# A change to a kernel

A Trainium2 kernel in raw Bass. Each change is traced through the code before it is run; then its result is given, and at the end why.

## The inputs

From the reference program:

~~~python
D_MODEL = 1024
BATCH = 1
SEQ = 512
DEPTH = 1
DEC_BATCH = 8
DEC_SEQ = 1
PAST_LEN = 4096
PAGE_SIZE = 128
D_MIX = D_MODEL
D_SSM = D_MIX // 2
D_GMLP = D_MIX - D_SSM
SSM_GROUP = 16
N_SSM_GROUPS = D_SSM // SSM_GROUP
SSM_STATE = 64
CHUNK = 128
N_GMLP_HEADS = 4
GMLP_HEAD = D_GMLP // N_GMLP_HEADS
N_EXPERT_GROUPS = 4
EXPERTS_PER_GROUP = 8
N_EXPERTS = N_EXPERT_GROUPS * EXPERTS_PER_GROUP
TOP_K_INNER = 2
D_EXPERT = D_MODEL // 2
D_IN = 2 * D_SSM + 2 * D_GMLP
EPS = 1e-6
DT_MIN = 1e-3
DT_MAX = 1e-1
kernel_name = 'hymba_s5_gmlp_hmoe_step'
~~~

The reference program's inputs, by name, type and shape:

~~~text
x_prompt: float32 [1, 512, 1024]
x_sample: float32 [8, 1, 1024]
state_ssm_re: float32 [1, 8, 32, 64]
state_ssm_im: float32 [1, 8, 32, 64]
norm1_g: float32 [1, 1024]
w_in: float32 [1, 1024, 2048]
lam_re: float32 [1, 32, 64]
lam_im: float32 [1, 32, 64]
log_dt: float32 [1, 32]
ssm_b_re: float32 [1, 32, 64, 16]
ssm_b_im: float32 [1, 32, 64, 16]
ssm_c_re: float32 [1, 32, 16, 64]
ssm_c_im: float32 [1, 32, 16, 64]
ssm_d: float32 [1, 32, 16]
gmlp_norm_g: float32 [1, 4, 128]
gmlp_w_s: float32 [1, 4, 128, 128]
gmlp_b_s: float32 [1, 4, 128]
out_norm_ssm_g: float32 [1, 512]
out_norm_gmlp_g: float32 [1, 512]
w_out: float32 [1, 1024, 1024]
norm2_g: float32 [1, 1024]
w_router_group: float32 [1, 1024, 4]
b_router_group: float32 [1, 4]
w_router_expert: float32 [1, 1024, 32]
b_router_expert: float32 [1, 32]
w_gate: float32 [1, 32, 1024, 512]
w_up: float32 [1, 32, 1024, 512]
w_down: float32 [1, 32, 512, 1024]
final_norm_g: float32 [1024]
~~~

## The kernel

This version passes the check below. Parts that the changes do not touch are left out, as marked.

~~~python
import itertools
import math
from contextlib import ExitStack
import concourse.bass as bass
from concourse import mybir
D = 1024
DS = 512
NP_, NS = 512, 8
NTOK = NP_ + NS
NT = 5
ROWS = [128, 128, 128, 128, NS]
KD = D // 128
NQ, NST = 16, 128
T = 4
# ... lines 15 to 18 left out
HALF = NTOK // 2
NH = 4
NG, EPG, NE = 4, 8, 32
DE = 512
# ... lines 23 to 28 stand in the diff
EMPTY = 2048
ROW = DE + 4
TWO_PI = 2.0 * math.pi
TWO_PI_IN, PI_IN = 6.283185, 3.1415925
# ... lines 33 to 37 left out
def build(nc, a, o):
# ... lines 39 to 41 left out
    with ctx:
        def sb(name, shape, dt=f32):
            return ctx.enter_context(nc.sbuf_tensor(name, shape, dt))
        def sem(name):
# ... lines 46 to 54 stand in the diff
            return front_c[:, at:at + n].rearrange(f"p ({' '.join(names)}) -> p {' '.join(names)}",
                                                   **dict(zip(names, shape)))
        def at_word(at, *shape):
            n = math.prod(shape)
            v = mem[:, at:at + n]
            names = "abcde"[:len(shape)]
            if len(shape) == 1:
                return v
            return v.rearrange(f"p ({' '.join(names)}) -> p {' '.join(names)}",
                               **dict(zip(names, shape)))
        def view(at, *shape):
            return at_word(ARENA + at, *shape)
# ... lines 67 to 109 left out
        part = cut(2848, NS, NQ)
        vsq_s = [at_word(24192 + 128 * h, 128) for h in range(3)] + [cut(2720, 128)]
# ... lines 112 to 115 left out
        Dc = pk[0:32, 72:88]
        h0T = pk[:, 88:344].rearrange("p (r n q) -> p r n q", r=2, n=NS)
        vsT = sc[:, 8:10, :].rearrange("p a q -> p (a q)").rearrange("p (h n) -> p h n", h=NH)
        tsm = [cut(0, 2, 512)[0:NS], cut(2048, 2, 512)[0:NS]]
# ... lines 120 to 135 stand in the diff
        fx = tiny[:, 66:71]
        epsc = tiny[:, 71:72]
        halfpi = tiny[:, 72:73]
        half_ss, half_mean, second = (tiny[:, 74 + k:75 + k] for k in range(3))
        row_base = tiny[:, 77:78]
        root_of = tiny[:, 78:80]
        g2 = tiny[:, 84:92]
        st = sb("st", [128, 64])
# ... lines 144 to 156 stand in the diff
        tbl = small(0, NE, 2).bitcast(i32)
        tblx = small(64, NX + 1, 2).bitcast(i32)
        ig = small(100, 2).bitcast(i32)
        isc = small(102, 2).bitcast(i32)
# ... lines 161 to 166 left out
        Wp, Wq, Wr, Wm = (small(226 + 10 * k, NT, 2) for k in range(4))
        thr = small(270, 8)
        one32 = small(278, NE)
        ex = small(310, NT, NG + 1)
# ... lines 171 to 191 stand in the diff
        iof = iot[:, 0:NE]
        xb = sb("xb", [1, NE + 1], i32)
        zeros = at_word(46656, D)
        ylast = y_kept[64:128]
        picks = small(376, NP_ + 32)
        tokens = cut(0, NTOK)[64:128]
        x2_root = tiny[:, 0:20].rearrange("p (t w) -> p t w", w=4)
        of_last = small(1016, 2, NT, 2, 2)
# ... lines 200 to 213 stand in the diff
        dve_step, act_step, pool_step = sem("dve_step"), sem("act_step"), sem("pool_step")
        ms_rdy, xg_rdy, dt_rdy, ang_rdy, trig_rdy, rms_rdy, diag_rdy, rs_ps, hn_rdy = map(
            sem, "ms_rdy xg_rdy dt_rdy ang_rdy trig_rdy rms_rdy diag_rdy rs_ps hn_rdy".split())
        vb_ps, vbp_ps, vb_ev, z4_rdy, vbs_sum = map(
            sem, "vb_ps vbp_ps vb_ev z4_rdy vbs_sum".split())
        ptst_rdy, qt_rdy, turn_rdy, rot_rdy = map(sem, "ptst_rdy qt_rdy turn_rdy rot_rdy".split())
        xa_ps, ua_copied, ub_copied, pt_ps, pt_copied, m_ps, m_copied, v_ps, v_used = map(
            sem, "xa_ps ua_copied ub_copied pt_ps pt_copied m_ps m_copied v_ps v_used".split())
        ga_ps, sig_ev, gr, vbn, dec_rdy, dec_used, h_rdy, h0_rdy, hout_rdy = map(
            sem, "ga_ps sig_ev gr vbn dec_rdy dec_used h_rdy h0_rdy hout_rdy".split())
        s_ps, s_ev, ub_ps, u_ev, yb_rdy, sqb_rdy, sumb_ps, rtb_rdy, mixb_rdy = map(
            sem, "s_ps s_ev ub_ps u_ev yb_rdy sqb_rdy sumb_ps rtb_rdy mixb_rdy".split())
        y_ps, y_ev, ya_rdy, sqa_rdy, suma_ps, rta_rdy, mixa_rdy = map(
            sem, "y_ps y_ev ya_rdy sqa_rdy suma_ps rta_rdy mixa_rdy".split())
        o_ps, o_ev, o_sc = sem("o_ps"), sem("o_ev"), sem("o_sc")
        wo_used = sem("wo_used")
        n2sq, n2rt, rest_in, x2T_ps, x2T_ev, lg_ps, lg_ev, wr_rdy, rt_rdy = map(
            sem, "n2sq n2rt rest_in x2T_ps x2T_ev lg_ps lg_ev wr_rdy rt_rdy".split())
        ex_in, ex_out, oh_rdy, pre_ps, tot_ps, slot_rdy, tbl_ps, tbl_rdy = map(
            sem, "ex_in ex_out oh_rdy pre_ps tot_ps slot_rdy tbl_ps tbl_rdy".split())
        iota_rdy, vals_rdy, xslot_rdy, xtbl_ps, xtbl_rdy = map(
            sem, "iota_rdy vals_rdy xslot_rdy xtbl_ps xtbl_rdy".split())
        gu_half, ig_rdy, is_rdy, gu_part = map(sem, "gu_half ig_rdy is_rdy gu_part".split())
        xx_ig, xx_in, xx_T, xx_Tev, xx_gu, xx_sg, xx_h, xx_hT, xx_hTev, xx_dn, xx_y, xx_out = map(
            sem, ("xx_ig xx_in xx_T xx_Tev xx_gu xx_sg xx_h xx_hT xx_hTev xx_dn xx_y xx_out").split())
        xg_in = [sem(f"xg_in{u}") for u in range(2)]
        y_out = [sem(f"y_out{u}") for u in range(2)]
        xgT_ps, xgT_ev, gu_ps, sg_rdy, h_done, hT_ps, hT_ev, dn_ps, y_cp = map(
            sem, "xgT_ps xgT_ev gu_ps sg_rdy h_done hT_ps hT_ev dn_ps y_cp".split())
        y_in = [sem(f"y_in{t}") for t in range(NT)]
        x2_out, root_out, zero_out, tokens_rdy, cw3_rdy, cw_ps, picks_rdy, rest_out, y_last = map(
            sem, "x2_out root_out zero_out tokens_rdy cw3_rdy cw_ps picks_rdy rest_out y_last".split())
        f_acc, f_ps, f_sum, f_sq, f_rt, f_done, f_out = map(sem, "f_acc f_ps f_sum f_sq f_rt f_done f_out".split())
        block = ctx.enter_context(nc.Block())
        w_gu = a["w_gu"]
        w_dn = a["w_down"]
        ORDER = (0, 4, 1, 2, 3)
        LAST_PS = [psA[:, 0:2, :], psA[:, 2:4, :], psB[:, 0:2, :], psA[:, 0:2, :], psB[:, 2, 0:D // 4]]
# ... lines 252 to 266 stand in the diff
            return ring[:, s, :].rearrange("p (k n) -> p k n", k=KD)
        def as4(s):
            return ring[:, s, :].rearrange("p (k n) -> p k n", k=4)
        def by_pair(ps):
            return ps[:, :, :].rearrange("p a (b c) -> p (a b) c", c=256)
# ... lines 272 to 274 left out
        def u_copy(ql, e, half):
            ps = (psA, psB)[half]
            src = ps[32 * ql:32 * ql + 32, :, 0:256].rearrange("p (m h) (b j) -> p j m h b", h=2, j=T)[:, 3 - e]
            dst = U[32 * e:32 * e + 32, :, NS:NS + NB].rearrange("p (x l) (h b) -> p l x h b", l=4, h=2)[:, ql, 2 * half:2 * half + 2]
            return dst, src
        U_SAMPLE = {3: 0, 0: NS + NB}
        def u_sample(ql, e, half):
            at, ps = U_SAMPLE[e], (psA, psB)[half]
            src = ps[32 * ql:32 * ql + 32, :, 256:256 + NS].rearrange("p (m h) n -> p h m n", h=2)[:, 1]
# ... lines 284 to 294 left out
        def _(sp):
            def unit(s, src):
                sp.dma_start(src[0], src[1]).then_inc(w_full[s], 16)
            for k in range(KD):
                sp.dma_start(xTg[:, k, :], a["x_T"][k]).then_inc(in_k[IN_GROUP[k]], 16)
                sp.dma_start(as8(6)[:, k, :], a["w_vb"][k]).then_inc(in_k[IN_GROUP[k]], 16)
# ... lines 301 to 316 left out
            sp.dma_start(y2_d[0:1024, :].rearrange("(a p) n -> p a n", p=128), zeros.unsqueeze(1).to_broadcast([128, 8, D])).then_inc(zero_out, 16)
            sp.dma_start(y2_d[1024:2 * NTOK, :], zeros[0:2 * NTOK - 1024]).then_inc(zero_out, 16)
            sp.wait_ge(ub_ps, 4)
            unit(7, (ring[:, 7, :], a["w_out"][0]))
            def load(q):
                e, j = UNITS[q]
                s = q % NSLOT
                unit(s, (ring[:, s, :], w_dn[e] if j == 2 else w_gu[2 * e + j]))
            def load_blocks(q, k0, k1):
                e, j = UNITS[q]
                s = q % NSLOT
                words = slice(2 * DE * k0, 2 * DE * k1)
                unit(s, (ring[:, s, words], (w_dn[e] if j == 2 else w_gu[2 * e + j])[:, words]))
# ... lines 330 to 335 left out
            def store_x2(n):
                t = ORDER[n]
                sp.wait_ge(o_ev, n + 1)
                sp.dma_start(x2_rows(t)[:, :, 0:DE], x2[0:ROWS[t], t, :].rearrange("p (h n) -> p h n", h=2)).then_inc(x2_out, 16)
            sp.wait_ge(s_ev, NH)
            sp.dma_start(g2, a["norm2_g"]).then_inc(rest_in, 16)
            sp.dma_start(brb[:, 0:NG], a["b_router_group"].to_broadcast([128, NG])).then_inc(rest_in, 16)
            sp.dma_start(brb[:, NG:], a["b_router_expert"].to_broadcast([128, NE])).then_inc(rest_in, 16)
# ... lines 344 to 360 left out
            load(6)
            load_blocks(10, 1, 3)
            sp.wait_ge(o_ev, NT)
            sp.dma_start(x2_rows(3)[:, 0, 0:DE], x2[:, 3, 0:DE]).then_inc(x2_out, 16)
            sp.wait_ge(o_ps, NT + 1)
            load_blocks(7, 0, 2)
            sp.wait_ge(o_ev, NT + 1)
# ... lines 368 to 403 stand in the diff
            sp.wait_ge(tokens_rdy, 3)
            for k in range(4):
                at = slice(32 * k, 32 * k + NS)
                sp.dma_start(gfq[at], a["final_norm_g"][WQ * k:WQ * k + WQ].unsqueeze(0).to_broadcast([NS, WQ])).then_inc(rest_in, 16)
                sp.dma_start(xq[at], x2_d[2 * NP_:2 * NTOK, WQ * (k % 2):WQ * (k % 2) + WQ].rearrange("(r h) n -> r h n", h=2)[:, k // 2]).then_inc(y_in[4], 16)
            sp.wait_ge(rest_out, 1)
            def residual(t):
                sp.dma_start(x2f[0:ROWS[t], t, :].rearrange("p (h n) -> p h n", h=2), x2_rows(t)[:, :, 0:DE]).then_inc(y_in[t], 16)
# ... lines 412 to 416 left out
            for t in range(4):
                if t >= 2:
                    residual(t)
                for c in range(2):
                    r0 = c * NTOK + t * 128
                    sp.dma_start(yin[0:ROWS[t], 2 * t + c, :], y2_d[r0:r0 + ROWS[t], :]).then_inc(y_in[t], 16)
            for q in range(4):
                for c in range(2):
                    sp.dma_start((yq0, yq1)[c][32 * q:32 * q + NS], y2_d[c * NTOK + NP_:c * NTOK + NTOK, WQ * q:WQ * q + WQ]).then_inc(y_in[4], 16)
            for t in range(4):
                sp.wait_ge(f_done, t + 1 if t < 3 else NT)
                sp.dma_start(o[0][0, t * 128:(t + 1) * 128, :], x2f[:, t, :]).then_inc(f_out, 16)
            sp.wait_ge(f_out, 16 * 8)
        @block.scalar
        def _(act):
# ... lines 432 to 443 left out
            def scale_x(k):
                act.wait_ge(in_k[IN_GROUP[k]], 32 * IN_GROUP.count(IN_GROUP[k]))
                A(xTg[:, k, :], xTg[:, k, :], ACT.Copy, scale=g1[:, k:k + 1]).then_inc(xg_rdy, 1)
# ... lines 447 to 455 left out
            A(pw[:, 4], pw[:, 1], ACT.Sin, scale=PI_IN).then_inc(trig_rdy, 1)
# ... lines 457 to 462 left out
            A(st[:, 8:13], st[:, 0:5], ACT.Sqrt, scale=1.0 / D, bias=epsc[:, :]).then_inc(rms_rdy, 1)
            act.wait_ge(diag_rdy, 1)
            for t in range(4):
                act.wait_ge(vb_ps, t + 1)
                A(vb[:, t, :], psA[:, t, :], ACT.Gelu, scale=st[:, 16 + t:17 + t]).then_inc(vb_ev, 1)
# ... lines 468 to 484 left out
            A(st[:, 24:44], st[:, 24:44], ACT.Sqrt, scale=1.0 / 128, bias=epsc[:, :]).then_inc(gr, 1)
# ... lines 486 to 497 left out
            A(r1, r1, ACT.Sin, scale=-TWO_PI_IN, bias=halfpi[:, :]).then_inc(rot_rdy, 1)
# ... lines 499 to 542 left out
            def root_of_sums(ready):
                A(rrow.rearrange("p (a n) -> p a n", a=2), psA[:, 0:2, 0:HALF], ACT.Sqrt, scale=1.0 / DS, bias=epsc[:, :]).then_inc(ready, 1)
# ... lines 545 to 556 left out
            def square(n, t):
# ... lines 558 to 561 left out
                A(ss[0:r, 1, t:t + 1], ss[0:r, 0, t:t + 1], ACT.Sqrt, scale=1.0 / D, bias=epsc[0:r, :]).then_inc(n2rt, 1)
            def store_root(n, t):
                r = ROWS[t]
                act.wait_ge(rt_rdy, n + 1 if n < NT - 1 else NT + 1)
                act.dma_start(x2_rows(t)[:, :, DE:ROW], x2_root[0:r, t:t + 1, :].to_broadcast([r, 2, 4])).then_inc(root_out, 16)
            def x2T_copy(n, t):
                act.wait_ge(x2T_ps, n + 1)
                r = ROWS[t]
                if t < 4:
                    A(hn2T[:, :, 0:r], own[t].rearrange("p a (b n) -> p (a b) n", n=128), ACT.Copy).then_inc(x2T_ev, 1)
                else:
                    A(hn2T_s, own[t][:, 0, 0:KD * NS].rearrange("p (k n) -> p k n", k=KD), ACT.Copy).then_inc(x2T_ev, 1)
# ... lines 574 to 587 left out
            for h in range(2):
                act.wait_ge(x2T_ps, NT + h)
                A(hn2T[:, 4 * h:4 * h + 4, :], own[3][:, h, :].rearrange("p (b n) -> p b n", n=128), ACT.Copy).then_inc(x2T_ev, 1)
# ... lines 591 to 593 left out
            A(ss[:, 1, 3:4], ss[:, 0, 3:4], ACT.Sqrt, scale=1.0 / D, bias=half_mean).then_inc(n2rt, 1)
# ... lines 595 to 598 left out
            def further(x0, x1, other):
                with act.If(x0 < x1), act.Fori(x0, x1) as x:
                    act.wait_ge(xx_gu, x + 1)
                    A(xsg[64:128], other[0:64, 1, :], ACT.Silu, scale=xxg[0:64, DE:DE + 1]).then_inc(xx_sg, 1)
                    act.wait_ge(xx_hT, x + 1)
                    A(xhT, other[:, 2, 0:256].rearrange("p (k c) -> p k c", k=4), ACT.Copy).then_inc(xx_hTev, 1)
                    act.wait_ge(xx_dn, x + 1)
                    A(xyst, other[:, 0, :], ACT.Copy).then_inc(xx_y, 1)
            def tile_step(s, i, u, before=True):
                ps, other = (psA, psB)[u], (psA, psB)[1 - u]
                x0 = act.value_load(xb[0:1, bass.ds(s, 1)], min_val=0, max_val=NX)
# ... lines 610 to 622 stand in the diff
            tile_step(0, 0, 0, before=False)
            act.wait_ge(picks_rdy, 1)
            tile_step(1, 0, 1)
# ... lines 626 to 628 left out
                tile_step(i * 2 + 2, i, 0)
            tile_step(NE - 3, NE // 2 - 2, 1)
            tail(NE - 3, NE // 2 - 2, 1)
# ... lines 632 to 646 stand in the diff
            act.wait_ge(dn_ps, NE)
            act.wait_ge(picks_rdy, 1)
            for h in range(2):
                A(ylast[:, 512 * h:512 * h + 512], psB[64 * h:64 * h + 64, 3, :], ACT.Copy).then_inc(y_last, 1)
            def root_of_sum(t, total):
                A(halves(yin[:, 2 * t, :]), total, ACT.Square, accum_out=fx[:, t:t + 1]).then_inc(f_sq, 1)
                act.wait_ge(f_sq, t + 1 if t == 0 else t + 2)
                A(ss[:, 2, t:t + 1], fx[:, t:t + 1], ACT.Sqrt, scale=1.0 / D, bias=epsc[:, :]).then_inc(f_rt, 1)
# ... lines 655 to 657 left out
            A(yq0, xq, ACT.Square, accum_out=sumq).then_inc(f_sq, 1)
# ... lines 659 to 662 left out
            A(rootq, ROW_SUMS, ACT.Sqrt, scale=1.0 / D, bias=epsc[:, :]).then_inc(f_rt, 1)
# ... lines 664 to 666 left out
            for q in range(4):
                act.dma_start(o[1].rearrange("b l d -> (b l) d")[:, WQ * q:WQ * q + WQ], xq[32 * q:32 * q + NS]).then_inc(f_out, 16)
        @block.vector
        def _(dve):
# ... lines 671 to 949 left out
            def place(n, t):
                r = ROWS[t]
                dve.wait_ge(pre_ps, (2, 2, 4, 4, 5)[n])
                before = psA[0:r, 1, 32 * n:32 * n + NE].unsqueeze(1).to_broadcast([r, 2, NE])
                link(tt(pr[0:r], oh12[0:r, t], before, ALU.mult))
                link(V.tensor_reduce(Wp[0:r, t, :], pr[0:r], AX.X, ALU.add))
                tt(row_oh[0:r, t], rank_at[0:r].unsqueeze(1).to_broadcast([r, 2, C]),
                   Wp[0:r, t, :].unsqueeze(2).to_broadcast([r, 2, C]), ALU.is_equal).then_inc(slot_rdy, 1)
# ... lines 958 to 980 left out
            def add_half(h):
                dve.wait_ge(o_ps, NT + h)
                half = x2[:, 3, 512 * h:512 * h + 512]
                tt(half, own[3][:, h, :], half, ALU.add).then_inc(o_ev, 1)
# ... lines 985 to 988 left out
            V.tensor_scalar(half_mean, half_ss, 1.0 / D, EPS, ALU.mult, ALU.add).then_inc(rt_rdy, 1)
# ... lines 990 to 1005 left out
            tt(ex[:, :, NG], m8[:, :, 1], m8[:, :, 0], ALU.subtract).then_inc(ex_in, 1)
# ... lines 1007 to 1029 left out
            link(tt(xoh, iot[:, 0:NX + 1].unsqueeze(1).to_broadcast([128, 2 * NT, NX + 1]),
                    tile.unsqueeze(2).to_broadcast([128, 2 * NT, NX + 1]), ALU.is_equal))
            tt(xentry, xoh.unsqueeze(3).to_broadcast([128, 2 * NT, NX + 1, 2]),
               vals.rearrange("p t j w -> p (t j) w").unsqueeze(2).to_broadcast([128, 2 * NT, NX + 1, 2]), ALU.mult).then_inc(xslot_rdy, 1)
            def gated_by(out, silu, up, root):
                return V.scalar_tensor_tensor(out, up, root, silu, ALU.mult, ALU.mult)
            def turned_rows(out, ps):
# ... lines 1037 to 1046 stand in the diff
                turned_rows(xxgT, ps[:, 0, :]).then_inc(xx_Tev, 1)
            def further(x0, x1, ps, other, turned=False):
                with dve.If(x0 < x1), dve.Fori(x0, x1) as x:
                    if not turned:
                        further_xT(x, ps)
                    dve.wait_ge(xx_sg, x + 1)
                    gated_by(xhh[0:64], xsg[64:128], other[64:128, 1, :], xxg[64:128, DE:DE + 1]).then_inc(xx_h, 1)
                    if turned:
                        with dve.If(x + 1 < x1):
                            further_xT(x + 1, ps)
            def tile_step(s, u, early=False):
                ps, other = (psA, psB)[u], (psA, psB)[1 - u]
                x0 = dve.value_load(xb[0:1, bass.ds(s, 1)], min_val=0, max_val=NX)
# ... lines 1060 to 1068 stand in the diff
            dve.wait_ge(xtbl_ps, 1)
            rows_of(tblx, psA[:, 3, 128:512], NX + 1).then_inc(xtbl_rdy, 1)
            dve.wait_ge(xtbl_rdy, 1)
            dve.wait_ge(ex_out, 1)
            link(V.tensor_reduce(R(1), ex[:, :, 0:NG], AX.X, ALU.add))
            link(V.reciprocal(R(2), R(1)))
            link(V.tensor_scalar(R(3), ex[:, :, NG], 1.0, None, ALU.add))
            link(V.reciprocal(R(3), R(3)))
            link(tt(cw[:, 0, :], R(3), R(2), ALU.mult))
            link(tt(cw[:, 1, :], cw[:, 0, :], ex[:, :, NG], ALU.mult))
# ... lines 1079 to 1090 left out
            dve.wait_ge(tokens_rdy, 1)
# ... lines 1092 to 1100 left out
            dve.wait_ge(tokens_rdy, 2)
            V.tensor_reduce(same_row, ident[:, :].rearrange("p (q r) -> p r q", q=4), AX.X, ALU.add)
            for q in range(4):
                ins = V.tensor_copy(cwq[32 * q:32 * q + NS], cw[0:NS, :, 4])
            ins.then_inc(picks_rdy, 1)
            with dve.Fori(1, NE // 2 - 2) as i:
# ... lines 1107 to 1126 stand in the diff
                        link(ins)
                ins.then_inc(f_acc, 1)
            for t in range(4):
                add_rows(t)
            def add_kept(t, count):
                dve.wait_ge(f_ps, count)
                dve.wait_ge(f_acc, t + 1)
                total = halves(x2f[:, t, :]) if t < 4 else xq
                tt(total, total, LAST_PS[t], ALU.add).then_inc(f_sum, 1)
            def scaled(t, count):
                dve.wait_ge(f_rt, count)
                link(V.reciprocal(ss[:, 3, t:t + 1], ss[:, 2, t:t + 1]))
                V.scalar_tensor_tensor(halves(x2f[:, t, :]), LAST_PS[t] if t in IN_PSUM else halves(x2f[:, t, :]), ss[:, 3, t:t + 1],
                                       halves(gfb), ALU.mult, ALU.mult).then_inc(f_done, 1)
# ... lines 1141 to 1151 left out
            V.scalar_tensor_tensor(xq, xq, scaleq, gfq, ALU.mult, ALU.mult).then_inc(f_done, 1)
            scaled(3, 5)
        @block.gpsimd
        def _(pool):
            G = nc.gpsimd
# ... lines 1157 to 1166 left out
            G.iota(idx, [[1, NB]], base=0, channel_multiplier=0, allow_small_or_imprecise_dtypes=True).then_inc(consts, 1)
            G.memset(ones_m, 1.0)
            G.memset(dec, 0.0)
            G.memset(QT, 0.0).then_inc(consts, 1)
# ... lines 1171 to 1173 left out
            G.memset(U[:, :, NS + NB:UC], 0.0).then_inc(consts, 1)
            pool.wait_ge(mid_in, 64)
            G.affine_select(out=WT, in_=WT, compare_op=ALU.is_ge, fill=0.0, base=0,
                            pattern=[[0, NH], [1, 128]], channel_multiplier=-1).then_inc(ws_masked, 1)
# ... lines 1178 to 1181 left out
            G.iota(iot, [[1, C]], base=0, channel_multiplier=0, allow_small_or_imprecise_dtypes=True).then_inc(iota_rdy, 1)
# ... lines 1183 to 1192 left out
            G.memset(H[:, :, :, NS:NS + 1], 0.0).then_inc(h0_rdy, 1)
            pool.wait_ge(s_ev, NH)
            G.memset(zeros, 0.0).then_inc(consts, 1)
            pool.wait_ge(st_out, 16 * 5)
            pool.wait_ge(rta_rdy, 1)
            at = rank_at.rearrange("p (g k i) -> p g k i", g=2, k=16)
            G.iota(at[:, :, :, 0], [[32, 2], [1, 16]], base=0, channel_multiplier=0, allow_small_or_imprecise_dtypes=True)
            G.iota(at[:, :, :, 1], [[32, 2], [-1, 16]], base=31, channel_multiplier=0, allow_small_or_imprecise_dtypes=True)
            for j in range(2):
                ins = G.iota(rowid[:, :, j], [[128, NT]], base=j * NTOK - EMPTY, channel_multiplier=1,
                             allow_small_or_imprecise_dtypes=True)
# ... lines 1204 to 1215 left out
            def wait_before(signal, count):
                count = count if isinstance(count, int) else pool.to_reg(count)
                pool.wait_ge(tbl_rdy, 1)
                pool.wait_ge(signal, count)
            def fetch_first(s):
                gather(xg[:, s, :], tbl[:, s, 0:1]).then_inc(xg_in[s], 16)
            def fetch(s, u):
                G.tensor_copy(ig[:, u:u + 1], tbl[:, bass.ds(s, 1), 0]).then_inc(ig_rdy, 1)
                wait_before(ig_rdy, s - 1)
                gather(xg[:, u, :], ig[:, u:u + 1]).then_inc(xg_in[u], 16)
            def store(s, n_stored, u):
                stored(pool, n_stored, u)
                G.tensor_copy(isc[:, u:u + 1], tbl[:, bass.ds(s, 1), 1]).then_inc(is_rdy, 1)
                wait_before(y_cp, s + 1)
                pool.wait_ge(is_rdy, s + 1)
                scatter(yst[:, u, :], isc[:, u:u + 1]).then_inc(y_out[u], 16)
            def fetch_further(x):
# ... lines 1233 to 1235 left out
                G.tensor_copy(igx[:, :], tblx[:, bass.ds(x, 1), :].rearrange("c t w -> c (t w)")).then_inc(xx_ig, 1)
                wait_before(xx_ig, x + 1)
                gather(xxg, igx[:, 0:1]).then_inc(xx_in, 16)
# ... lines 1239 to 1244 left out
            def tile_step(s, i, u, before=True):
                pool.wait_ge(xgT_ev, s + 1)
                fetch(s + 2, u)
                x0, x1, x_next = (pool.value_load(xb[0:1, bass.ds(s + k, 1)], min_val=0, max_val=NX) for k in range(3))
                further(x0, x1)
                with pool.If(x1 < x_next):
                    fetch_further(x1)
                if before:
# ... lines 1253 to 1266 stand in the diff
            G.memset(picks[:, NTOK:NP_ + 32], 0.0)
            G.memset(cwq, 0.0).then_inc(tokens_rdy, 1)
            tile_step(2, 0, 0)
            with pool.Fori(1, NE // 2 - 2) as i:
# ... lines 1271 to 1278 stand in the diff
            with pool.If(x1 < x2_):
                fetch_further(x1)
            further(x1, x2_)
            G.memset(tiny[:, 25:26], 0.0).then_inc(rest_out, 1)
            with pool.If(x2_ > 0):
                wait_before(xx_out, x2_ * 16)
            G.memset(igx[:, 0:1], 0).then_inc(rest_out, 1)
        @block.tensor
        def _(pe):
            def mm(out, lhsT, rhs, start, stop):
                return nc.tensor.matmul(out, lhsT, rhs, start=start, stop=stop, skip_group_check=True)
# ... lines 1290 to 1298 left out
            for k in range(KD):
                pe.wait_ge(xg_rdy, k + 1)
                if k == 7:
# ... lines 1302 to 1305 left out
                    mm(psB[:, 1, 0:NS], ones_m[0:NS], diag[0:NS, 4, 0:NS], True, True).then_inc(rs_ps, 1)
# ... lines 1307 to 1322 left out
            pe.wait_ge(w_full[7], 16)
            for m in range(4):
                if m < 2:
                    pe.wait_ge(vb_ev, 2 * m + 2)
                if m == 2:
                    pe.wait_ge(hn_rdy, KD + 1)
                if m == 3:
                    pe.wait_ge(z4_rdy, 1)
                to_T((psA, psB)[m // 2], 2 * (m % 2), as8(7), m, BLOCKS, hn_rdy if m == 0 else None).then_inc(xa_ps, 1)
# ... lines 1332 to 1364 left out
            pe.wait_ge(w_full[6], 16)
            for m in range(4):
# ... lines 1367 to 1371 left out
                to_T(psA, 2 * (m % 2), as8(6), m, EVEN).then_inc(ga_ps, 1)
# ... lines 1373 to 1431 left out
            def logits_half(h):
# ... lines 1433 to 1435 left out
                if h:
                    ins.then_inc(lg_ps, 1)
# ... lines 1438 to 1445 left out
            def logits(n, t):
# ... lines 1447 to 1450 left out
                ins.then_inc(lg_ps, 1)
            def count_before(n, t):
# ... lines 1453 to 1458 left out
                mm(out, trib[0:r, 0:r], ohb[0:r, t, :], n == 0, True).then_inc(pre_ps, 1)
            pe.wait_ge(w_full[6], 32)
# ... lines 1461 to 1466 left out
            pe.wait_ge(w_full[7], 48)
# ... lines 1468 to 1514 left out
            def further_table():
                pe.wait_ge(xslot_rdy, 2)
                for n, (t, j) in enumerate(itertools.product(range(NT), range(2))):
                    r = ROWS[t]
                    for g in range(2):
                        ins = mm(psA[C * g:C * g + C, 3, 128:128 + 2 * (NX + 1)], row_oh[0:r, t, j, :],
                                 xentry[0:r, 2 * t + j].rearrange("p x w -> p (x w)"), n == 0, n == 2 * NT - 1)
                ins.then_inc(xtbl_ps, 1)
            def x_T(out, x):
                for j in range(4):
                    ins = tr(out[:, 128 * j:128 * j + 128], x[:, 128 * j:128 * j + 128])
                return ins
            def gate_up(out, xT, e, half=None, halfway=None):
# ... lines 1528 to 1539 stand in the diff
                        ins.then_inc(gu_part, 1)
                return ins
            def h_T(out, h):
                for k in range(4):
# ... lines 1544 to 1554 stand in the diff
                pe.wait_ge(slot_rdy, 1)
                pe.wait_ge(signal, count)
            def turn_further(x, ps):
                wait_before(xx_in, (x + 1) * 16)
                x_T(ps[:, 0, :], xxg).then_inc(xx_T, 1)
            def used_further(n):
                wait_before(xx_y, n)
            def further(x0, x1, ps, other, e, n_xT=0, n_h=0, turned=False):
                with pe.If(x0 < x1), pe.Fori(x0, x1) as x:
# ... lines 1564 to 1566 left out
                    if n_h:
                        pe.wait_ge(h_done, n_h)
                    gate_up(other[:, 1, :], xxgT, e).then_inc(xx_gu, 1)
# ... lines 1570 to 1572 left out
                    h_T(other[:, 2, :], xhh[0:64]).then_inc(xx_hT, 1)
                    pe.wait_ge(xx_hTev, x + 1)
                    if n_xT:
                        pe.wait_ge(xgT_ev, n_xT)
                    down(other[:, 0, :], xhT, e).then_inc(xx_dn, 1)
                    if turned:
                        with pe.If(x + 1 < x1):
                            used_further(x + 1)
                            turn_further(x + 1, ps)
                    else:
                        used_further(x + 1)
            def turn_rows(s):
                wait_before(xg_in[s % 2], (s // 2 + 1) * 16)
                x_T((psA, psB)[s % 2][:, 0, :], xg[:, s % 2, :]).then_inc(xgT_ps, 1)
            def bound(k):
                return pe.value_load(xb[0:1, k:k + 1], min_val=0, max_val=NX)
            def tile_step(s, x0, x1, before=True, halfway=None):
                u = s % 2
# ... lines 1591 to 1605 stand in the diff
            x0, x1 = bound(0), bound(1)
            keep_busy(5)
            pe.wait_ge(xg_in[0], 16)
            x_T(psA[:, 0, :], xg[:, 0, :]).then_inc(xgT_ps, 1)
            further_table()
            x0, x1 = tile_step(0, x0, x1, before=False, halfway=lambda: turn_rows(1))
            def last_weights():
                pe.wait_ge(cw3_rdy, 1)
                for n, (t, j) in enumerate(itertools.product(range(NT), range(2))):
                    r = ROWS[t]
                    ins = mm(psB[0:C, 3, 0:8], row_oh[0:r, t, j, :], cw3[0:r, t, j].rearrange("p e w -> p (e w)"), n == 0, n == 2 * NT - 1)
                ins.then_inc(cw_ps, 1)
            x0, x1 = tile_step(1, x0, x1, halfway=last_weights)
            pe.wait_ge(picks_rdy, 1)
# ... lines 1620 to 1649 stand in the diff
                        pe.wait_ge(y_last, 3 + h)
                    ins = mm(LAST_PS[t][:, h, :], picks[:, 128 * t:128 * t + 128], y_kept[:, 512 * h:512 * h + 512], t not in IN_PSUM, True)
                ins.then_inc(f_ps, 1)
            pe.wait_ge(tokens_rdy, 2)
            pe.wait_ge(picks_rdy, 2)
            def rest(t):
                pe.wait_ge(f_acc, t + 1)
                for h in range(2):
                    mm(LAST_PS[t][:, h, :], ident[:, :], x2f[:, t, 512 * h:512 * h + 512], True, False)
# ... lines 1659 to 1724 left out
~~~

## The check

Each version is built for the chip and then run in the instruction-level simulator with its race detector on. The run must end, and the outputs must be finite and agree with the reference within bounds. A version can fail by a data race, a semaphore race, a deadlock, NaN or inf, wrong values, a read of memory that it has not written, or a refusal by the build. The simulator fills memory that was never written with NaN and refuses most reads of bytes that still belong to an earlier tile.

## Change 1, to the kernel above

~~~diff
--- before.py
+++ after.py
@@ -23,6 +23,7 @@
 C = 64
 NX = 2 * NTOK // C
 NSLOT, UNIT = 11, 4096
+NHALF, HALF_UNIT, NFULL = 23, 2048, 12
 FRONT_SLOTS = 6
 ARENA = FRONT_SLOTS * UNIT
 EPS = 1e-6
@@ -46,9 +47,9 @@
             return ctx.enter_context(nc.semaphore(name))
         x2_d = nc.dram_tensor("x2_d", (2 * NTOK, ROW), f32, kind="Internal").ap()
         y2_d = nc.dram_tensor("y2_d", (2 * NTOK, D), f32, kind="Internal").ap()
-        mem = sb("mem", [128, ARENA + 24928])
+        mem = sb("mem", [128, ARENA + 24928 + 3072])
         ring = mem[:, 0:NSLOT * UNIT].rearrange("p (s n) -> p s n", n=UNIT)
-        front_c = sb("front_c", [128, 3072])
+        front_c = mem[:, ARENA + 24928:ARENA + 24928 + 3072]
         def cut(at, *shape):
             n = math.prod(shape)
             names = "abcde"[:len(shape)]
@@ -120,16 +121,17 @@
         hn2T = cut(1024, KD, 128)
         squared = [cut(0, D), cut(2048, D)]
         x2 = view(12288, NT, D)
-        xg = at_word(45056, 2, ROW)
-        hT = at_word(47116, 2, 4, C)
-        yst = cut(0, 2, DE)
-        gated = cut(1024, 2, DE)
-        xgT = cut(2048, 2, KD, C)
+        xg = at_word(47104, 2, ROW)
+        hT = at_word(48136, 4, C)
+        yst = at_word(49500, 2, DE)
+        gated = at_word(50524, DE)
+        xgT = at_word(51036, KD, C)
         sg, hh = gated, gated
-        gfb = at_word(0, D)
-        y_kept = at_word(D, D)
-        x2f = at_word(8 * UNIT, 4, D)
-        yin = at_word(9 * UNIT, 8, D)
+        gfb = at_word(8 * HALF_UNIT, D)
+        y_kept = at_word(8 * HALF_UNIT + D, D)
+        xgT_last = at_word(9 * HALF_UNIT + D, KD, C)
+        x2f = at_word(10 * HALF_UNIT, 4, D)
+        yin = at_word(12 * HALF_UNIT, 8, D)
         ident = sb("ident", [128, 128])
         tiny = sb("tiny", [128, 96])
         ss = tiny[:, 34:66].rearrange("p (a n) -> p a n", a=4)
@@ -144,13 +146,13 @@
         def early(at, *shape):
             return view(22368 + at, *shape)
         def small(at, *shape):
-            return view(23808 + at, *shape)
+            return view(23828 + at, *shape)
         def as_bf16(v):
             return v.bitcast(bf16)
-        LG = early(0, NT, 36)
+        LG = early(1256, NT, 36)
         hn2T_s = early(1080, KD, NS)
-        s4 = early(180, 3, NG)
-        s32 = early(192, 5, NE)
+        s4 = at_word(46144, 3, NG)
+        s32 = at_word(46160, 5, NE)
         wr = early(400, KD, 36)
         entry = as_bf16(early(688, NT * 2 * NE)).rearrange("p (t j e w) -> p t j e w", t=NT, j=2, e=NE)
         pr = early(1008, 2, NE)
@@ -171,21 +173,21 @@
         row_oh = as_bf16(small(376, NT * C)).rearrange("p (t j c) -> p t j c", t=NT, j=2)
         oh12 = small(696, NT, 2, NE)
         brb = small(336, 36)
-        xxg = at_word(46088, ROW)
+        xxg = at_word(51548, ROW)
         xyst = xxg[:, 0:DE]
-        xxgT = at_word(46604, KD, C)
-        xsg = at_word(46604, DE)
-        xhT = at_word(47628, 4, C)
+        xxgT = at_word(52064, KD, C)
+        xsg = at_word(52064, DE)
+        xhT = hT
         xhh = xsg
-        xprod = cut(1024, 2 * NT, NE)
-        xtile = cut(1344, 3, 2 * NT)
-        xoh = as_bf16(cut(1376, NT * (NX + 1))).rearrange("p (k x) -> p k x", k=2 * NT)
-        xentry = as_bf16(cut(1472, 2 * NT * (NX + 1))).rearrange("p (k x w) -> p k x w", k=2 * NT, w=2)
-        xrow = cut(1664, 4, NE)
+        xprod = cut(0, 2 * NT, NE)
+        xtile = cut(320, 3, 2 * NT)
+        xoh = as_bf16(cut(352, NT * (NX + 1))).rearrange("p (k x) -> p k x", k=2 * NT)
+        xentry = as_bf16(cut(448, 2 * NT * (NX + 1))).rearrange("p (k x w) -> p k x w", k=2 * NT, w=2)
+        xrow = cut(640, 4, NE)
         vi = sb("vi", [128, C])
         iot = vi[:, :]
-        rank_at = early(1160, C)
-        ids = cut(1792, 4, 2 * NE)
+        rank_at = early(1192, C)
+        ids = cut(768, 4, 2 * NE)
         ohb = sb("ohb", [128, NT, 32], bf16)
         trib = sb("trib", [128, 128], bf16)
         oneb = sb("oneb", [128, 128], bf16)
@@ -200,14 +202,14 @@
         cw3 = as_bf16(small(1056, NT * 2 * 4)).rearrange("p (t j e w) -> p t j e w", t=NT, j=2, e=2)
         tok_cw = tiny[64:128, 92:96]
         WQ = D // 4
-        xq, yq0, yq1, gfq = (at_word(2 * D + WQ * k, WQ) for k in range(4))
+        xq, yq0, yq1, gfq = (at_word(9 * HALF_UNIT + WQ * k, WQ) for k in range(4))
         cwq, sumq, rootq, scaleq = tiny[:, 20:22], tiny[:, 22:23], tiny[:, 23:24], tiny[:, 24:25]
         same_row = st[:, 0:32]
         psA = ctx.enter_context(nc.psum_tensor("psA", [128, 4, 512], f32))
         psB = ctx.enter_context(nc.psum_tensor("psB", [128, 4, 512], f32))
         in_k = [sem(f"in_k{k}") for k in range(KD // 2)]
         x_in = [sem(f"x_in{u}") for u in range(2)]
-        w_full = [sem(f"w_full{s}") for s in range(NSLOT)]
+        w_full = [sem(f"w_full{s}") for s in range(NFULL)]
         pk_in, b_in, mid_in = map(sem, "pk_in b_in mid_in".split())
         st_out = sem("st_out")
         consts, ws_masked = sem("consts"), sem("ws_masked")
@@ -252,15 +254,17 @@
         ROW_SUMS = psB[:, 3, 0:1]
         IN_PSUM = (0, 3)
         PRIOR = {6: 2, 7: 3 + 1, 9: 3, 10: 2}
-        PIECES = {0: ((0, 1), (1, 2), (2, 4)), 1: ((0, 2), (2, 4))}
         UNITS = [(0, 0), (0, 1)]
         for e in range(1, NE - 2):
             UNITS += [(e, 0), (e, 1), (e - 1, 2)]
         UNITS += [(NE - 3, 2)] + [(e, j) for e in range(NE - 2, NE) for j in range(3)]
-        def place_of(e, j):
+        def landed(e, j):
             q = UNITS.index((e, j))
-            before = PRIOR.get(q % NSLOT, 0) + (len(PIECES.get(q % NSLOT, (0,))) - 1 if q >= NSLOT else 0)
-            return q % NSLOT, (q // NSLOT + 1 + before) * 16
+            loads = [1 + PRIOR.get(n, 0) if n < NSLOT else 3 if n == NSLOT else 2 for n in range(q % NFULL, q + 1, NFULL)]
+            return w_full[q % NFULL], 16 * sum(loads)
+        def quarter(e, j, k):
+            at = (2 * UNITS.index((e, j)) + k // 2) % NHALF * HALF_UNIT + k % 2 * D
+            return mem[:, at:at + D]
         X_ROWS = [3, 2]
         IN_GROUP = [0, 1, 2, 2, 3, 3, 3, 3]
         def as8(s):
@@ -368,36 +372,41 @@
             sp.dma_start(x2_rows(3)[:, 1, 0:DE], x2[:, 3, DE:D]).then_inc(x2_out, 16)
             sp.wait_ge(rt_rdy, NT + 1)
             sp.dma_start(x2_rows(3)[:, :, DE:ROW], x2_root[:, 3:4, :].to_broadcast([128, 2, 4])).then_inc(root_out, 16)
+            load_blocks(7, 2, 4)
+            load_blocks(10, 3, 4)
             sp.wait_ge(x2_out, 16 * (NT + 1))
             sp.wait_ge(xg_in[0], 16)
-            load_blocks(7, 2, 4)
             load_blocks(9, 3, 4)
-            load_blocks(10, 3, 4)
-            def load_piece(q, n):
+            def load_half(q, half, parts=((0, 2),)):
+                if q >= 3 * NE:
+                    return
                 e, j = UNITS[q]
-                s = q % NSLOT
-                k0, k1 = PIECES[s][n]
-                sp.dma_start(ring[:, s, 2 * DE * k0:2 * DE * k1],
-                             (w_dn[e] if j == 2 else w_gu[2 * e + j])[:, 2 * DE * k0:2 * DE * k1]).then_inc(w_full[s], 16)
+                at = (2 * q + half) % NHALF * HALF_UNIT
+                src = w_dn[e] if j == 2 else w_gu[2 * e + j]
+                for k0, k1 in parts:
+                    sp.dma_start(mem[:, at + D * k0:at + D * k1],
+                                 src[:, HALF_UNIT * half + D * k0:HALF_UNIT * half + D * k1]).then_inc(w_full[q % NFULL], 16)
+            load_half(NSLOT, 0)
             sp.wait_ge(gu_part, 1)
-            load_piece(NSLOT, 0)
+            load_half(NSLOT, 1, ((0, 1),))
             sp.wait_ge(gu_part, 2)
-            load_piece(NSLOT, 1)
+            load_half(NSLOT, 1, ((1, 2),))
             sp.wait_ge(gu_half, 1)
-            load_piece(NSLOT, 2)
+            load_half(NSLOT + 1, 0)
             sp.wait_ge(gu_part, 3)
-            load_piece(NSLOT + 1, 0)
+            load_half(NSLOT + 1, 1)
             sp.wait_ge(gu_ps, 1)
-            load_piece(NSLOT + 1, 1)
-            for q in range(NSLOT + 2, 3 * NE):
-                e_old, j_old = UNITS[q - NSLOT]
+            load_half(NSLOT + 2, 0)
+            for n in range(2, 3 * NE - NSLOT):
+                e_old, j_old = UNITS[n]
                 if j_old == 0:
                     sp.wait_ge(gu_half, e_old + 1)
                 elif j_old == 1:
                     sp.wait_ge(gu_ps, e_old + 1)
                 else:
                     sp.wait_ge(dn_ps, e_old + 1)
-                load(q)
+                load_half(n + NSLOT, 1)
+                load_half(n + NSLOT + 1, 0)
             sp.wait_ge(dn_ps, NE - 3)
             sp.dma_start(gfb, a["final_norm_g"].unsqueeze(0).to_broadcast([128, D])).then_inc(rest_in, 16)
             sp.wait_ge(gu_ps, NE - 2)
@@ -610,13 +619,15 @@
                 x1 = act.value_load(xb[0:1, bass.ds(s + 1, 1)], min_val=0, max_val=NX)
                 further(x0, x1, other)
                 act.wait_ge(gu_ps, s + 1)
-                A(sg[64:128, u, :], ps[0:64, 1, :], ACT.Silu, scale=root_of[0:64, u:u + 1]).then_inc(sg_rdy, 1)
+                if before:
+                    act.wait_ge(h_done, s)
+                A(sg[64:128, :], ps[0:64, 1, :], ACT.Silu, scale=root_of[0:64, u:u + 1]).then_inc(sg_rdy, 1)
                 if before:
                     tail(s - 1, i, 1 - u)
             def tail(s, n_stored, u):
                 ps = (psA, psB)[u]
                 act.wait_ge(hT_ps, s + 1)
-                A(hT[:, u, :, :], ps[:, 2, 0:256].rearrange("p (k c) -> p k c", k=4), ACT.Copy).then_inc(hT_ev, 1)
+                A(hT, ps[:, 2, 0:256].rearrange("p (k c) -> p k c", k=4), ACT.Copy).then_inc(hT_ev, 1)
                 act.wait_ge(dn_ps, s + 1)
                 stored(act, n_stored, u)
                 A(yst[:, u, :], ps[:, 3, :], ACT.Copy).then_inc(y_cp, 1)
@@ -632,15 +643,17 @@
             x0, x1, x2_ = (act.value_load(xb[0:1, NE - 2 + k:NE - 1 + k], min_val=0, max_val=NX) for k in range(3))
             further(x0, x1, psB)
             act.wait_ge(gu_ps, NE - 1)
-            A(sg[64:128, 0, :], psA[0:64, 1, :], ACT.Silu, scale=root_of[0:64, 0:1]).then_inc(sg_rdy, 1)
+            act.wait_ge(h_done, NE - 2)
+            A(sg[64:128, :], psA[0:64, 1, :], ACT.Silu, scale=root_of[0:64, 0:1]).then_inc(sg_rdy, 1)
             further(x1, x2_, psA)
             act.wait_ge(hT_ps, NE - 1)
-            A(hT[:, 0, :, :], psA[:, 2, 0:256].rearrange("p (k c) -> p k c", k=4), ACT.Copy).then_inc(hT_ev, 1)
+            A(hT, psA[:, 2, 0:256].rearrange("p (k c) -> p k c", k=4), ACT.Copy).then_inc(hT_ev, 1)
             act.wait_ge(gu_ps, NE)
-            A(sg[64:128, 1, :], psB[0:64, 1, :], ACT.Silu, scale=root_of[0:64, 1:2]).then_inc(sg_rdy, 1)
+            act.wait_ge(h_done, NE - 1)
+            A(sg[64:128, :], psB[0:64, 1, :], ACT.Silu, scale=root_of[0:64, 1:2]).then_inc(sg_rdy, 1)
             A(fx[:, 0:1], epsc[:, :], ACT.Sqrt)
             act.wait_ge(hT_ps, NE)
-            A(hT[:, 1, :, :], psB[:, 2, 0:256].rearrange("p (k c) -> p k c", k=4), ACT.Copy).then_inc(hT_ev, 1)
+            A(hT, psB[:, 2, 0:256].rearrange("p (k c) -> p k c", k=4), ACT.Copy).then_inc(hT_ev, 1)
             act.wait_ge(dn_ps, NE - 1)
             for h in range(2):
                 A(y_kept[0:C, 512 * h:512 * h + 512], psA[64 * h:64 * h + 64, 3, :], ACT.Copy).then_inc(y_last, 1)
@@ -1037,10 +1050,10 @@
                 by_half = lambda v: v.rearrange("p (h j) c -> p h j c", h=2)
                 return tt(by_half(out), ps.rearrange("p (j h c) -> p h j c", h=2, c=C),
                           by_half(g2.unsqueeze(2).to_broadcast([128, KD, C])), ALU.mult)
-            def xT_copy(s, u):
+            def xT_copy(s, u, out=xgT):
                 dve.wait_ge(xgT_ps, s + 1)
                 V.tensor_copy(root_of[:, u:u + 1], xg[:, u, DE:DE + 1])
-                turned_rows(xgT[:, u], (psA, psB)[u][:, 0, :]).then_inc(xgT_ev, 1)
+                turned_rows(out, (psA, psB)[u][:, 0, :]).then_inc(xgT_ev, 1)
             def further_xT(x, ps):
                 dve.wait_ge(xtbl_rdy, 1)
                 dve.wait_ge(xx_T, x + 1)
@@ -1060,9 +1073,12 @@
                 x1 = dve.value_load(xb[0:1, bass.ds(s + 1, 1)], min_val=0, max_val=NX)
                 further(x0, x1, ps, other)
                 if early:
+                    dve.wait_ge(gu_ps, 1)
                     xT_copy(s + 1, 1 - u)
+                else:
+                    dve.wait_ge(hT_ps, s)
                 dve.wait_ge(sg_rdy, s + 1)
-                gated_by(hh[0:64, u, :], sg[64:128, u, :], ps[64:128, 1, :], root_of[64:128, u:u + 1]).then_inc(h_done, 1)
+                gated_by(hh[0:64, :], sg[64:128, :], ps[64:128, 1, :], root_of[64:128, u:u + 1]).then_inc(h_done, 1)
                 if not early:
                     xT_copy(s + 1, 1 - u)
             xT_copy(0, 0)
@@ -1107,20 +1123,23 @@
                 tile_step(i * 2 + 1, 1)
                 tile_step(i * 2 + 2, 0)
             tile_step(NE - 3, 1)
-            xT_copy(NE - 1, 1)
+            dve.wait_ge(dn_ps, NE - 4)
+            xT_copy(NE - 1, 1, xgT_last)
             x0, x1, x2_ = (dve.value_load(xb[0:1, NE - 2 + k:NE - 1 + k], min_val=0, max_val=NX) for k in range(3))
             with dve.If(x0 < x1):
                 further_xT(x0, psA)
             further(x0, x1, psA, psB, turned=True)
+            dve.wait_ge(hT_ps, NE - 2)
             dve.wait_ge(sg_rdy, NE - 1)
-            gated_by(hh[0:64, 0, :], sg[64:128, 0, :], psA[64:128, 1, :], root_of[64:128, 0:1]).then_inc(h_done, 1)
+            gated_by(hh[0:64, :], sg[64:128, :], psA[64:128, 1, :], root_of[64:128, 0:1]).then_inc(h_done, 1)
             further(x1, x2_, psB, psA)
+            dve.wait_ge(hT_ps, NE - 1)
             dve.wait_ge(sg_rdy, NE)
-            gated_by(hh[0:64, 1, :], sg[64:128, 1, :], psB[64:128, 1, :], root_of[64:128, 1:2]).then_inc(h_done, 1)
+            gated_by(hh[0:64, :], sg[64:128, :], psB[64:128, 1, :], root_of[64:128, 1:2]).then_inc(h_done, 1)
             def add_rows(t):
                 dve.wait_ge(y_in[t], 48 if t < 4 else 64 + 128)
                 acc, rows, by = ((x2f[:, t, :], yin[:, 2 * t:2 * t + 2, :], cw[:, :, t]) if t < 4
-                                 else (xq, at_word(2 * D + WQ, 2, WQ), cwq))
+                                 else (xq, at_word(9 * HALF_UNIT + WQ, 2, WQ), cwq))
                 for j in range(2):
                     ins = V.scalar_tensor_tensor(acc, rows[:, j], by[:, j:j + 1], acc, ALU.mult, ALU.add)
                     if j == 0:
@@ -1253,14 +1272,13 @@
                     store(s - 1, i, 1 - u)
             fetch_first(0)
             fetch_first(1)
-            pool.wait_ge(lg_ps, NT)
-            G.iota(tokens, [[2, NTOK]], base=0, channel_multiplier=0, allow_small_or_imprecise_dtypes=True).then_inc(tokens_rdy, 1)
             pool.wait_ge(zero_out, 32)
-            pool.wait_ge(tokens_rdy, 1)
             pool.wait_ge(xtbl_rdy, 1)
             x_first = pool.value_load(xb[0:1, 1:2], min_val=0, max_val=NX)
             with pool.If(x_first > 0):
                 fetch_further(0)
+            G.iota(tokens, [[2, NTOK]], base=0, channel_multiplier=0, allow_small_or_imprecise_dtypes=True).then_inc(tokens_rdy, 1)
+            pool.wait_ge(tokens_rdy, 1)
             tile_step(0, 0, 0, before=False)
             tile_step(1, 0, 1)
             pool.wait_ge(cw_ps, 1)
@@ -1271,8 +1289,8 @@
                 tile_step(i * 2 + 1, i, 1)
                 tile_step(i * 2 + 2, i, 0)
             tile_step(NE - 3, NE // 2 - 2, 1)
-            pool.wait_ge(dn_ps, NE - 3)
-            G.memset(at_word(2 * D, 4 * WQ), 0.0).then_inc(tokens_rdy, 1)
+            pool.wait_ge(dn_ps, NE - 4)
+            G.memset(at_word(9 * HALF_UNIT, 4 * WQ), 0.0).then_inc(tokens_rdy, 1)
             store(NE - 3, NE // 2 - 2, 1)
             x0, x1, x2_ = (pool.value_load(xb[0:1, NE - 2 + k:NE - 1 + k], min_val=0, max_val=NX) for k in range(3))
             further(x0, x1)
@@ -1528,12 +1546,11 @@
                 for k in range(KD):
                     if k == 4 and halfway:
                         halfway()
-                    unit, count = place_of(e, k // 4)
                     if k % 4 == 0:
-                        pe.wait_ge(w_full[unit], count)
-                    w = as8(unit)
-                    mm(out[0:64], xT[:, k, :], w[:, 2 * (k % 4), :], k == 0, k == KD - 1)
-                    ins = mm(out[64:128], xT[:, k, :], w[:, 2 * (k % 4) + 1, :], k == 0, k == KD - 1)
+                        pe.wait_ge(*landed(e, k // 4))
+                    w = quarter(e, k // 4, k % 4)
+                    mm(out[0:64], xT[:, k, :], w[:, 0:DE], k == 0, k == KD - 1)
+                    ins = mm(out[64:128], xT[:, k, :], w[:, DE:D], k == 0, k == KD - 1)
                     if k == 3 and half:
                         ins.then_inc(half, 1)
                     if k in (0, 1, 5) and half and e == 0:
@@ -1544,11 +1561,10 @@
                     ins = tr(out[:, C * k:C * k + C], h[:, 128 * k:128 * k + 128])
                 return ins
             def down(out, hT_, e):
-                unit, count = place_of(e, 2)
-                pe.wait_ge(w_full[unit], count)
+                pe.wait_ge(*landed(e, 2))
                 for k in range(4):
                     for h in range(2):
-                        ins = mm(out[64 * h:64 * h + 64], hT_[:, k, :], as4(unit)[:, k, 512 * h:512 * h + 512], k == 0, k == 3)
+                        ins = mm(out[64 * h:64 * h + 64], hT_[:, k, :], quarter(e, 2, k)[:, 512 * h:512 * h + 512], k == 0, k == 3)
                 return ins
             def wait_before(signal, count):
                 count = count if isinstance(count, int) else pe.to_reg(count)
@@ -1591,15 +1607,15 @@
                 ps, other = (psA, psB)[u], (psA, psB)[1 - u]
                 pe.wait_ge(xgT_ev, s + 1)
                 further(x0, x1, ps, other, s, n_h=s)
-                gate_up(ps[:, 1, :], xgT[:, u], s, half=gu_half, halfway=halfway).then_inc(gu_ps, 1)
+                gate_up(ps[:, 1, :], xgT, s, half=gu_half, halfway=halfway).then_inc(gu_ps, 1)
                 if before:
                     wait_before(h_done, s)
-                    h_T(other[:, 2, :], hh[0:64, 1 - u, :]).then_inc(hT_ps, 1)
+                    h_T(other[:, 2, :], hh[0:64, :]).then_inc(hT_ps, 1)
                     turn_rows(s + 1)
                 x_next = bound(s + 2)
                 if before:
                     pe.wait_ge(hT_ev, s)
-                    down(other[:, 3, :], hT[:, 1 - u], s - 1).then_inc(dn_ps, 1)
+                    down(other[:, 3, :], hT, s - 1).then_inc(dn_ps, 1)
                 return x1, x_next
             keep_busy(8)
             pe.wait_ge(xslot_rdy, 1)
@@ -1620,30 +1636,30 @@
             for s in range(2, NE - 2):
                 x0, x1 = tile_step(s, x0, x1)
             pe.wait_ge(h_done, NE - 2)
-            h_T(psB[:, 2, :], hh[0:64, 1, :]).then_inc(hT_ps, 1)
+            h_T(psB[:, 2, :], hh[0:64, :]).then_inc(hT_ps, 1)
             turn_rows(NE - 1)
             pe.wait_ge(xgT_ev, NE - 1)
             with pe.If(x0 < x1):
                 turn_further(x0, psA)
             x2_ = bound(NE)
             pe.wait_ge(hT_ev, NE - 2)
-            down(psB[:, 3, :], hT[:, 1], NE - 3).then_inc(dn_ps, 1)
+            down(psB[:, 3, :], hT, NE - 3).then_inc(dn_ps, 1)
             further(x0, x1, psA, psB, NE - 2, n_xT=NE, turned=True)
-            gate_up(psA[:, 1, :], xgT[:, 0], NE - 2).then_inc(gu_ps, 1)
+            gate_up(psA[:, 1, :], xgT, NE - 2).then_inc(gu_ps, 1)
             with pe.If(x0 < x1):
                 used_further(x1)
             pe.wait_ge(xgT_ev, NE)
             further(x1, x2_, psB, psA, NE - 1, n_xT=NE, n_h=NE - 1)
             def turn_h():
                 pe.wait_ge(h_done, NE - 1)
-                h_T(psA[:, 2, :], hh[0:64, 0, :]).then_inc(hT_ps, 1)
-            gate_up(psB[:, 1, :], xgT[:, 1], NE - 1, halfway=turn_h).then_inc(gu_ps, 1)
+                h_T(psA[:, 2, :], hh[0:64, :]).then_inc(hT_ps, 1)
+            gate_up(psB[:, 1, :], xgT_last, NE - 1, halfway=turn_h).then_inc(gu_ps, 1)
             pe.wait_ge(hT_ev, NE - 1)
-            down(psA[:, 3, :], hT[:, 0], NE - 2).then_inc(dn_ps, 1)
+            down(psA[:, 3, :], hT, NE - 2).then_inc(dn_ps, 1)
             pe.wait_ge(h_done, NE)
-            h_T(psB[:, 2, :], hh[0:64, 1, :]).then_inc(hT_ps, 1)
+            h_T(psB[:, 2, :], hh[0:64, :]).then_inc(hT_ps, 1)
             pe.wait_ge(hT_ev, NE)
-            down(psB[:, 3, :], hT[:, 1], NE - 1).then_inc(dn_ps, 1)
+            down(psB[:, 3, :], hT, NE - 1).then_inc(dn_ps, 1)
             def kept(t, halves=(0, 1)):
                 for h in halves:
                     if t == 0:
~~~

### Trace

1. Hunks in order.
   - Constants for 23 half slots and 12 load semaphores.
   - `front_c` becomes the tail of `mem`.
   - `xg`, `yst`, `xxg`, `xxgT` move. `hT`, `gated`, `xgT` lose their second buffer and `xhT` becomes `hT`. The final buffers move to half-slot addresses.
   - `small`, `LG`, `s4`, `s32`, `rank_at`, `xprod`…`ids` move.
   - `landed` and `quarter` replace `place_of`. SP loads by halves, and two `load_blocks` calls move up.
   - ACT and DVE gain waits on `h_done`, `hT_ps`, `gu_ps`, `dn_ps`. Pool moves the `tokens` iota and loses its `lg_ps` wait. PE uses the single buffers.

2. Space. `mem` is 24576+24928+3072 = 52576 words, which is 210304 bytes. The old `mem` and `front_c` together held the same, so growth is zero. One semaphore is added.

3. Late layout in words:
   - half slots 0..47104
   - `xg` 47104..48136
   - `hT` 48136..48392
   - `small` from 48404; its last piece, `small(1056, 40 words)`, ends at 49500
   - `yst` 49500..50524
   - `gated` ..51036
   - `xgT` ..51548
   - `xxg` ..52064
   - `xxgT` ..52576, the exact end

   No two of these overlap; aliases such as `xhT`/`hT` and `xsg`/`xxgT` are meant to.

4. Do the half-slot addresses agree? `load_half` writes at `(2 * q + half) % NHALF * HALF_UNIT`. `quarter` reads at `(2*q + k//2) % 23 * 2048 + k%2*1024`. For q<11 this equals 4096q+1024k, the old `ring` place that `load_blocks` fills. For q=11 it is half 22 (45056..47104), then half 0. These are consistent.

5. Is each half consumed before reload?
   - `gu_part` 1 (k=0) frees words 0..1024 for `load_half(NSLOT, 1, ((0, 1),))`. `gu_part` 2 frees 1024..2048.
   - `gu_half` 1 frees half 1 for (12,0), since 24%23=1. `gu_part` 3 (k=5) frees half 2 for (12,1). `gu_ps` 1 frees half 3 for (13,0).
   - Loop n=2, unit (1,0), waits for `gu_half` 2 and loads (13,1) into half 4 and (14,0) into half 5, exactly unit 2's halves. In general (n+11,1) takes half 2n and (n+12,0) takes 2n+1.
   - Last n=84, unit (28,1), waits for `gu_ps` 29 and loads (95,1). (96,0) returns at once.

   The further tiles of an expert run on PE before its `gate_up`, so their weight reads are also behind these increments. The Trainium skill states that matmuls start and complete in program order.

6. Load counts.
   - q=0 waits for 16. q=12 shares `w_full[0]` and waits for 16+32=48.
   - q=11 has its own semaphore with three loads, 48. q=9 has 1+3 loads, 64; q=7 has 1+4, 80.
   - A sharing unit q+12 starts its first half only after unit q was consumed, so no wait can be met by a later unit's increment.

   Each wait is for the whole sum, as the skill's DMA page requires when several engines post completions. It closes.

7. Single `xgT`: can `xT_copy(s+1)` overwrite it under `gate_up(s)`? DVE first passes `dve.wait_ge(sg_rdy, s + 1)`, which ACT raises after `gu_ps` s+1. The early tile copies before that wait, and `dve.wait_ge(gu_ps, 1)` was added there. Row set 31 goes to `xgT_last`, so `gate_up` 30 still finds its own in `xgT`.

8. Single `gated`. ACT writes `sg` of s after `act.wait_ge(h_done, s)`, so the gating of s-1 has read it. DVE writes `hh` after `hT_ps` s, so `h_T(s-1)` has read it.
   - s=0 needs neither.
   - s=1 waits for `hT_ps` 1, given by PE tile 1 after `gate_up(1)`, which needs `xgT_ev` 2 from the early copy.
   - Middle s: PE gives `gu_ps`, waits for `h_done` s (DVE's previous step), then gives `hT_ps` s. ACT needs `gu_ps` s+1 and `h_done` s. DVE needs `hT_ps` s and `sg_rdy` s+1.

   There is no cycle.

9. Last two tiles. ACT waits for `h_done` 30, then `h_done` 31. DVE waits for `hT_ps` 30 and 31. PE raises `hT_ps` 31 in `turn_h`, inside `gate_up` 31, before any need of `h_done` 32. `sg` 31 needs `gu_ps` 32 and `h_done` 31, both available. The chain ends.

10. Shared `hT`/`xhT`. In tile s the further copy happens after ACT passed `dn_ps` s-1 in the previous tail. The tail copy of s-1 follows `act.wait_ge(xx_dn, x + 1)`. At the end the copy for 31 has no `dn_ps` wait ahead of it: could it overwrite what `down` of 30 reads? It waits for `hT_ps` 32, from `h_T`, which PE issues after that `down`; PE's ordered completion closes this.

11. `tokens` (49504..50024, partitions 64..128) now covers `xprod`, `xtile`, `xoh` and part of `xentry`. The iota now stands after `pool.wait_ge(xtbl_rdy, 1)`, which follows `xtbl_ps`, so the table matmuls have read `xentry`. The removed `lg_ps` wait is implied by that later point. `yst` still overlaps `tokens`; ACT's `act.wait_ge(picks_rdy, 1)` before tile 1 precedes the first `yst` write.

12. Early scratch under the new `xg`: `wr` 47344..47632, `entry` 47632..47952, `pr` 47952..48016, `hn2T_s` 48024..48088. The first gather indexes with `tbl`, which depends on logits, placement and the `entry` matmul. `LG` (48200..48380) and `rank_at` (48136..48200) lie only under `hT`, first written after `h_done` 1. `s4`/`s32` (46144..46320) lie in half 22, loaded after `sp.wait_ge(xg_in[0], 16)`. Their exact last reads, and the wait ahead of `fetch_first`, are in lines left out.

13. `zeros` is 46656..47680, under `xg` and half 22. `fetch_first` precedes `zero_out` 32 on Pool. `wr` lies inside `zeros` and its values feed the routing, so its load must already be ordered after the zero stores; that wait is among lines left out, and the gather comes later through the logits.

14. `load_blocks(7, 2, 4)` and `load_blocks(10, 3, 4)` now precede the `x2_out` and `xg_in` waits. They write 30720..32768 and 44032..45056; `x2` is 36864..41984, so neither touches it. Slot 7 held `w_out`, read out by `o_ps` NT+1. Any earlier tenant of 44032..45056 is not printed.

15. Final buffers.
   - Half 8 is (28,1): `gfb` follows `dn_ps` 29.
   - Half 9 is the first half of (27,2): the `xq` memset and `xgT_last` follow `dn_ps` 28, which is NE-4.
   - Halves 10..15 hold parts of (27,2), (29,0), (29,1), (28,2): all done by `gu_ps` 30 and `dn_ps` 29, both waited on by SP.
   - The final units occupy halves 0..7 and 17..22, clear of these.

16. No fault was found. The riskiest new access is the shared `hT` copy for tile 31, closed by `act.wait_ge(hT_ps, NE)` with PE's ordered completion; next come the early aliases whose lines are left out. The forecast is a pass, with a data race in early scratch as the remaining doubt.

Verdict before the run: it passes the check (chance of passing: 75 in 100).

### Result

The version passed the check.

## Why change 1 passed

A near version failed with a data race:

~~~text
RaceCondition: Serialization hazard (Pool instruction with Q7 core 0 writing SBUF partitions 64-79 then Pool instruction with Q7 core 4 writing SBUF partitions 64-79): the earlier instruction is Pool instruction #34 and engine Pool is only synchronized with Pool instructions through #31 when the current instruction issues; two Q7 cores both reading, or both writing, the same 16 SBUF partitions at the same time can corrupt data and hang the Pool engine (seen on trn2 hardware). Make the Pool engine wait for the earlier instruction's completion before it issues the current one.
Earlier instruction:
[cut]
~~~

From that version to this one:

~~~diff
--- before.py
+++ after.py
@@ -1279,4 +1279,5 @@
                 fetch_further(0)
             G.iota(tokens, [[2, NTOK]], base=0, channel_multiplier=0, allow_small_or_imprecise_dtypes=True).then_inc(tokens_rdy, 1)
+            pool.wait_ge(tokens_rdy, 1)
             tile_step(0, 0, 0, before=False)
             tile_step(1, 0, 1)
~~~

The easiest break was on Pool. The change moves the `tokens` iota below `fetch_further(0)`, next to `tile_step(0, 0, 0, before=False)`. The line that keeps it right is `pool.wait_ge(tokens_rdy, 1)`, directly after the iota. The near version differs only by lacking it.

`tokens = cut(0, NTOK)[64:128]` starts at partition 64. Q7 cores are counted from the operand's start, so core 0 writes partitions 64-79. The tile step then issues `G.tensor_copy(ig[:, u:u + 1], tbl[:, bass.ds(s, 1), 0])` over all 128 partitions from 0, where core 4 writes 64-79. The message names exactly cores 0 and 4 on 64-79. That this iota and this copy are the pair is likely, since the instructions are cut from the message.

The tile step's own `pool.wait_ge(xgT_ev, s + 1)` is raised by DVE after a row copy and says nothing about the iota. The deciding rule comes from the message: Pool must wait for the earlier instruction's completion. The Trainium skill's GPSIMD page agrees that consecutive Pool instructions are no barrier between cores.

The old kernel had the same wait on `tokens_rdy`, placed after the `zero_out` wait and before `xtbl_rdy`, hence before any later Pool write.

On a chip. No chip run of this version is shown, and a pass in the simulator leaves that open.

The trace in hindsight. The forecast was right. One statement in step 12 is false: it says that `hT` is first written after `h_done` 1, but `xhT` is now `hT`, and a further tile of expert 0 copies into it before PE's `gate_up` of tile 0, hence before `h_done` 1. Steps 5 to 10 closed the real slot and single-buffer risks. The gap is in steps 1 and 11: both follow the moved iota, neither mentions the `tokens_rdy` wait moved with it or the Pool instruction that follows, and step 16 names another access as riskiest. Steps 12 and 13 rested on left-out lines for `s4`/`s32`, `wr` and `zeros`, and step 14 for other tenants of the moved loads. The pass settles these early aliases for the simulator's check.

To carry over. When a Pool instruction whose operand starts at partition 64 is moved, look at the next Pool instruction on the same partitions with another start (both reading, or both writing, them), and find between them a wait that covers the first one's completion, or an explicit drain; a wait on another engine's unrelated semaphore does not serve.
